# A change to a kernel

A Trainium2 kernel in raw Bass. Each change is traced through the code before it is run; then its result is given, and at the end why.

## The inputs

From the reference program:

~~~python
D_MODEL = 1024
BATCH = 1
SEQ = 256
DEPTH = 1
N_MEM = 256
EPS = 1e-6
HEAD_DIM = 64
DIL_PATTERNS = ((128, 1), (512, 4), (2048, 16))
N_GROUPS = len(DIL_PATTERNS)
ATTN_SLOTS = 4
ATTN_HEADS = N_GROUPS * ATTN_SLOTS
ATTN_WIDTH = ATTN_HEADS * HEAD_DIM
ATTN_OUT = ATTN_SLOTS * HEAD_DIM
ROT_DIM = HEAD_DIM // 4
ROPE_THETA = 500000.0
CONV_WIDTH = 768
CONV_K = 3
MEM_HEADS = 4
MEM_HEAD_DIM = 128
MEM_WIDTH = MEM_HEADS * MEM_HEAD_DIM
N_BRANCH = 3
IN_SIZES = (ATTN_WIDTH, ATTN_WIDTH, ATTN_WIDTH, CONV_WIDTH, CONV_WIDTH, CONV_WIDTH,
            MEM_WIDTH, N_BRANCH * D_MODEL)
IN_COLS = sum(IN_SIZES)
IN_SPLITS = tuple(int(c) for c in np.cumsum(IN_SIZES)[:-1])
N_EXPERT_GROUPS = 4
EXPERTS_PER_GROUP = 8
N_EXPERTS = N_EXPERT_GROUPS * EXPERTS_PER_GROUP
TOP_K = 2
EXPERT_FF = 512
MOE_BLOCK = 256
GRID_W = 64
CTX_LEN = 256
D_MIX = 2 * D_MODEL
SSD_WIDTH = D_MIX // 2
SSD_HEAD_DIM = 64
SSD_HEADS = SSD_WIDTH // SSD_HEAD_DIM
SSD_GROUPS = 2
SSD_STATE = 128
def setup_inputs(seed=0):
    out = dict(first_inputs(seed))
    for name, value in second_inputs(seed + 1).items():
        if name != "x":
            out[name + "_2"] = value
    return out
def setup_inputs(seed=0):
    import zlib
    import numpy as np
    out = dict(_drawn_inputs(seed))
    spreads = {}
    factors = {'g_mem': 8.0,
     'g_qn_attn': 6.019,
     'g_kn_attn': 4.198,
     'g_qn_mem': 8.0,
     'g_kn_mem': 4.044,
     'b_router_group': 23.408,
     'b_router_expert': 27.01,
     'ctx_2': 3.821,
     'c_ctx_2': 3.101,
     'b_ada_2': 3.05,
     'conv_b_ssd_2': 64.0,
     'd_skip_ssd_2': 64.0,
     'norm_w_ssd_2': 12.024,
     'norm_w_gdn_2': 2.727,
     'ln2_b_2': 2.856,
     'g_ffn': 3.724}
    for name, (base, spread) in spreads.items():
        noise = np.random.default_rng([zlib.crc32(name.encode()), seed]).standard_normal(out[name].shape)
        drawn = base * np.exp(spread * noise) if base else spread * noise
        out[name] = __import__('jax').numpy.asarray(drawn.astype(out[name].dtype))
    for name, factor in factors.items():
        out[name] = (out[name] * factor).astype(out[name].dtype)
    return out
~~~

## The kernel

This version passes the check below. Parts that the changes do not touch are left out, as marked.

~~~python
from contextlib import ExitStack
import concourse.bass as bass
import numpy as np
from concourse import mybir
F32 = mybir.dt.float32
I32 = mybir.dt.int32
ALU = mybir.AluOpType
ACT = mybir.ActivationFunctionType
AX = mybir.AxisListType
P = 128
D = 1024
KD = D // P
SEQ = 256
# ... lines 14 to 19 stand in the diff
EPS = 1e-6
LN_EPS = 1e-5
FAR = -1e30
# ... lines 23 to 25 left out
ROT = DH // 8
# ... lines 27 to 30 left out
CAP = 32
# ... lines 32 to 40 left out
SSD_HEADS, SSD_P, SSD_G, SSD_N = 16, 64, 2, 128
GDN_HEADS, GDN_DH = 8, 128
# ... lines 43 to 61 left out
        assert key not in self.at, key
# ... lines 63 to 72 left out
def expert_phases():
    phases = [("start", 0.0)]
    for e in range(EXPERTS):
# ... lines 76 to 79 left out
        if e % 4 == 1 and e // 4 + 1 < QUADS:
            phases.append((f"gather {e // 4 + 1}", 3.7))
        if e % 4 == 1 and e // 4:
# ... lines 83 to 99 stand in the diff
        if n == 1:
            phases.append(("decays", 1.0))
        if n == 3:
# ... lines 103 to 105 left out
    first = {"rows": 4.0, "gram": 4.0, "rep": 4.0, "kS": 10.0}
    return phases + [(f"{phase} {m}", first.get(phase, delta[phase]) if m == 0 else delta[phase])
                     for phase, m in delta_phases(range(4))]
def mixed_schedule():
    experts, context = expert_phases(), context_phases()
    total = sum(cost for _, cost in context)
    order, given, taken = [], 0.0, 0
    for i, (phase, _) in enumerate(experts):
# ... lines 114 to 122 left out
    before = ["in0", "in1", "in2", "in3", "in4", "in9", "mk0", "mk1"]
# ... lines 124 to 126 left out
    for stream, phase in schedule:
# ... lines 128 to 137 left out
    after = ["xb0", "xb1", "xb2", "k0", "k1", "v0", "v1", "q0", "q1", "gt0", "gt1", "z0", "z1"]
# ... lines 139 to 142 left out
def two_block_kernel(nc, a, out):
    before_experts, mixed_names, after_experts = weight_stream(SCHEDULE)
    ctx = ExitStack()
    with ctx:
# ... lines 147 to 154 left out
        ident, ones, upto, since, below, above, blk16, off_below, off_above, slot_row = (const[:, i, :] for i in range(10))
# ... lines 156 to 170 left out
        area = sb("area", [P, AREA])
# ... lines 172 to 199 left out
        S = at(28684, 3, 2, SEQ)
# ... lines 201 to 275 left out
        y_root = small(1, 768, NT, SSD_G)
# ... lines 277 to 287 left out
        qT = at(20096, GDN_HEADS, SEQ)
        y_ssd = at(12288, NT, D)
# ... lines 290 to 298 left out
        y_tmp = at(29568, 512)
        gate_silu = at(30080, NT, D)
        z_silu = at(32128, NT, D)
        ssd_gain = at(14336, D)
        def delta_buffers(wide, keys, triangle, MT_at, M2_at, U_at, T_at, K_at, QK_at, small_at):
            return {"spread": at(wide, 16, GDN_HEADS, 16), "rep": at(wide, 16, GDN_HEADS, 16), "XT": at(wide, GDN_HEADS, P),
                    "kT": at(keys, GDN_HEADS, P), "A": at(triangle, GDN_HEADS, P), "MT": at(MT_at, GDN_HEADS, P),
                    "M2T": at(M2_at, GDN_HEADS, P), "U": at(U_at, GDN_HEADS, P), "T": at(T_at, GDN_HEADS, P),
                    "M": at(K_at, GDN_HEADS, P), "k_rest": at(K_at, GDN_HEADS, P), "QK": [at(place, GDN_HEADS, P) for place in QK_at],
# ... lines 308 to 314 stand in the diff
        o_square = at(33152, D)
        yoT = at(8192, 2 * KD, SEQ)
        mod_rows = at(4096, 4, D)
# ... lines 318 to 324 left out
        order = TileOrder()
# ... lines 326 to 328 left out
        def wait_filled(eng, key):
            n, bank, _ = order.at[key]
            eng.wait_ge(filled, n + 1)
            return psum[:, bank, :]
        def drain_of(key):
            return drained[order.at[key][1]]
        def wait_drained(eng, key):
            _, bank, turn = order.at[key]
            eng.wait_ge(drained[bank], turn + 1)
        s = {name: sem(name) for name in (
# ... lines 339 to 345 left out
            "rest_gate_in", "rest_up_in", "rest_down_in", "rest_h2_turned", "rest_h2_ready", "dta_in", "xdt_ready",
            "x_ready", "x_scaled", "c_cleared", "c_cols_ready", "part_filled", "part_ready", "parts_ready",
            "out_done", "mod_in", "hctx_ready", "hlat_ready", "pads_ready", "conv_ready", "channels_ready", "abs_ready",
# ... lines 349 to 355 stand in the diff
            kind, i = name.rstrip("0123456789"), int(name[len(name.rstrip("0123456789")):] or 0)
            if name.startswith("w2"):
# ... lines 358 to 422 left out
        STEPS = ((0, 0, 0), (1, 0, 1), (0, 1, 1), (1, 1, 0), (0, 2, 2), (1, 2, 3), (0, 3, 3), (1, 3, 2))
        LATENT = range(4, 8)
        CHANNELS = ([(kind, i) for kind, n in (("xs", 8), ("bm", 2), ("k", 8), ("v", 8)) for i in range(n)],
# ... lines 426 to 432 stand in the diff
            if side and kind in ("bm", "cm", "q"):
                return {"bm": bmT, "cm": cmT, "q": qT}[kind][:, i, :]
# ... lines 435 to 477 left out
                nc.tensor.matmul(open_tile(("state", m, g)), bm[side][:, t, g * P:(g + 1) * P],
                                 x_rest[side][m % 2 if side == 0 else 0][:, g * 512:(g + 1) * 512],
                                 start=True, stop=True).then_inc(filled, 1)
        def gdn_pe(pe, steps, open_tile, transposes):
            for phase, m in delta_phases(steps):
                d, ci, c = STEPS[m]
                side, t = c // NT, c % NT
                tok, b, state = slice(t * P, (t + 1) * P), delta[side], gdn_state[d]
                def eight(key, h, lhs, rhs):
                    dst = open_tile((key, m, h))
                    for i in range(4):
                        last = nc.tensor.matmul(dst[:, i * P:(i + 1) * P], lhs(4 * h + i), rhs(4 * h + i), start=True, stop=True)
                    last.then_inc(filled, 1)
                def of(name):
                    return lambda head: b[name][:, head, :]
                if phase == "rows":
                    pe.wait_ge(s["kn_ready"], c + 1)
                    for h in range(2):
                        transposes(("gkT", m, h), [k_gdn[side][:, t, head * P:(head + 1) * P] for head in range(4 * h, 4 * h + 4)])
                    for h in range(2):
                        transposes(("gR", m, h), [cum[side][:, d, t, 16 + head:17 + head].to_broadcast([P, P])
                                                  for head in range(4 * h, 4 * h + 4)])
                if phase == "gram":
# ... lines 501 to 506 stand in the diff
                    pe.wait_ge(s["spread_ready"], m + 1)
                    columns = b["spread"].rearrange("p i h j -> p (i h j)")
                    for q in range(4):
                        nc.tensor.matmul(open_tile(("gRep", m, q)), blk16, columns[:, 512 * q:512 * q + 512],
                                         start=True, stop=True).then_inc(filled, 1)
                if phase == "kS" and ci:
                    for h in range(2):
                        wait_drained(pe, ("gS", m - 2, h))
                        eight("gK", h, of("kT"), lambda head: state[:, head, :])
                if phase == "M":
                    pe.wait_ge(s["XT_ready"], m + 1)
                    for h in range(2):
                        pe.wait_ge(s["off_ready"], 2 * m + h + 1)
                        eight("gM", h, of("XT"), of("A"))
                        eight("gMT", h, of("A"), of("XT"))
                if phase == "u":
                    for h in range(2):
                        if ci:
                            pe.wait_ge(s["r_ready"], 2 * (m - 2) + h + 1)
                            eight("gu", h, of("XT"), of("T"))
                        else:
                            pe.wait_ge(s["kv_ready"], 2 * m + h + 1)
                            eight("gu", h, of("XT"), of("U"))
                if phase == "M2":
                    for h in range(2):
                        wait_drained(pe, ("gM", m, h))
                        wait_drained(pe, ("gMT", m, h))
                        eight("gM2", h, of("M"), of("MT"))
                if phase == "t":
                    for h in range(2):
                        wait_drained(pe, ("gM2", m, h))
                        wait_drained(pe, ("gu", m, h))
                        eight("gT", h, of("M2T"), of("U"))
                if phase == "w":
# ... lines 541 to 552 stand in the diff
                        eight("gv", h, of("MT"), of("U"))
                if phase == "out":
                    for h in range(2):
                        wait_drained(pe, ("gv", m, h))
                        if side:
                            wait_drained(pe, ("gQK", m, h))
                            eight("go2", h, lambda head: b["QK"][m % 2][:, head, :], of("U"))
                        if ci < 3:
                            pe.wait_ge(s["k_rest_ready"], 2 * m + h + 1)
# ... lines 562 to 586 left out
        def second_block_pe(pe, open_tile, unit, used, transposes, product, tokens_by_weights, split_product):
# ... lines 588 to 604 left out
            def gate_tiles(steps_of):
                for kind, i, t in steps_of:
                    if t == 0:
                        gate_tiles.w, = unit(f"{kind}{i}")
# ... lines 609 to 614 stand in the diff
                    wait_drained(pe, ("turned", 1, n))
            for i, m in enumerate(LATENT):
                d, ci, c = STEPS[m]
                tok = slice((c - 2) * P, (c - 1) * P)
                dst = open_tile(("cb", m))
                for g in range(SSD_G):
                    last = nc.tensor.matmul(dst[:, g * P:(g + 1) * P], bmT[:, g, tok], cmT[:, g, tok], start=True, stop=True)
                last.then_inc(filled, 1)
                for q in range(4):
                    dst = open_tile(("ssd_rows", m, q))
                    for j in range(4):
                        last = nc.tensor.transpose(dst[:, j * P:(j + 1) * P],
                                                   cum[1][:, d, c - 2, 4 * q + j:4 * q + j + 1].to_broadcast([P, P]), ident)
                    last.then_inc(filled, 1)
                for g in range(SSD_G):
                    wait_drained(pe, ("state", m - 2, g))
# ... lines 631 to 637 stand in the diff
                    dst = open_tile(("y_inner", m, g))
                    for j in range(8):
                        h = 8 * g + j
# ... lines 641 to 651 left out
            def mod_sum(tile):
                pe.wait_ge(s["part_ready"], tile - MOD_FIRST + 1)
                if tile > MOD_FIRST:
                    pe.wait_ge(s["mod_drained"], tile - MOD_FIRST)
                nc.tensor.matmul(psum[:, 7, :], ad_pick[:, 0:1].to_broadcast([P, P]), ad_part, start=True, stop=True)\
                  .then_inc(s["mod_filled"], 1)
            def q_sums(t):
                pe.wait_ge(s["q_square_ready"], t + 1)
                dst = open_tile(("q_sums", t))
                for h in range(GDN_HEADS):
                    last = nc.tensor.matmul(dst[:, h:h + 1], q_square[:, h, :], ones[:, 0:1], start=True, stop=True)
# ... lines 663 to 669 stand in the diff
                        mod_sum(tile - 1)
                    if tile < 12:
                        mod_part(tile)
                if phase in ("M2 4", "M2 5"):
                    q_sums(int(phase[-1]) - 4)
            pe.wait_ge(s["y_ready"], NT * SSD_G)
            for src, rows in enumerate((y_ssd, o_gdn)):
                for t in ((0, 1), (1, 0))[src]:
                    if src:
                        pe.wait_ge(s["o_normed"], 2 - t)
# ... lines 680 to 705 left out
            for t in range(NT):
                pe.wait_ge(s["h_ffn_ready"], t + 1)
# ... lines 708 to 742 left out
        def cumulate_act(eng, side):
            eng.wait_ge(s["cum_ready"], side + 1)
            for rows in (cum_exp, total, rest):
                src = cum if rows is cum_exp else rows
                nc.scalar.activation(rows[side], src[side], ACT.Exp).then_inc(s["cum_exp"], 1)
# ... lines 748 to 774 left out
        def key_squares_act(eng, side):
# ... lines 776 to 778 left out
            for t in range(NT):
                for h in range(GDN_HEADS):
                    nc.scalar.activation(k_junk[side][:, t, h, :], k_gdn[side][:, t, h * P:(h + 1) * P],
                                         ACT.Square, accum_out=k_root[side][:, t, h:h + 1]).then_inc(s["k_sums"], 1)
        def gdn_act(eng, steps):
            for phase, m in delta_phases(steps):
# ... lines 785 to 810 left out
                if phase == "kS" and ci:
                    for h in range(2):
# ... lines 813 to 815 left out
                        for i in range(4):
                            head = 4 * h + i
                            ins = nc.scalar.activation(b["T"][:, head, :], src[:, i * P:(i + 1) * P], ACT.Copy,
                                                       scale=beta_cum[side][:, d, t, head:head + 1])
                        ins.then_inc(drain_of(("gK", m, h)), 1)
# ... lines 821 to 854 left out
        def second_block_act(eng, root, copy_out):
            columns_act(1, copy_out)
            decay_columns_act(eng, 1)
            for n in range(len(CHANNELS[1]) + 1):
# ... lines 859 to 861 left out
                    activate_act(eng, 1, n - 1)
                if n == 3:
                    decays_act(eng, 1)
# ... lines 865 to 874 stand in the diff
                if i == 0:
                    root(k_root[1])
            def part_out(tile):
                eng.wait_ge(s["part_filled"], tile - MOD_FIRST + 1)
# ... lines 879 to 885 stand in the diff
                    root(y_root)
                if phase == "u 6":
# ... lines 888 to 904 left out
        def decays_dve(eng, side, step, link):
# ... lines 906 to 910 left out
            v.tensor_tensor(raw[side][:, :, 32:48], src[:, :, 48:64],
                            gate_bias[:, 32:48].unsqueeze(1).to_broadcast([P, NT, 16]), ALU.add).then_inc(drain_of(("dta", side)), 1)
# ... lines 913 to 927 left out
        def cumulate_dve(eng, side, step):
# ... lines 929 to 933 left out
            v.tensor_tensor(rest[side], total[side], cum[side], ALU.subtract).then_inc(s["cum_ready"], 1)
        def beta_cum_dve(eng, side):
            eng.wait_ge(s["beta_ready"], side + 1)
            eng.wait_ge(s["cum_exp"], 3 * side + 3)
            for d in range(2):
                nc.vector.tensor_tensor(beta_cum[side][:, d, :, :], beta[side][:, :, 8 * d:8 * d + 8],
                                        cum_exp[side][:, d, :, 16:24], ALU.mult).then_inc(s["beta_cum_ready"], 1)
# ... lines 941 to 967 left out
        def ssd_state_dve(eng, m, link, spread):
            v = nc.vector
            d, ci, c = STEPS[m]
            side, t, state = c // NT, c % NT, ssd_state[STEPS[m][0]]
            for g in range(SSD_G):
                key = ("state", m, g)
                if ci:
# ... lines 975 to 977 left out
                    v.tensor_tensor(state[:, g, :], src, state[:, g, :], ALU.add).then_inc(drain_of(key), 1)
                else:
                    v.tensor_copy(state[:, g, :], wait_filled(eng, key)).then_inc(drain_of(key), 1)
        gdn_heads = lambda ap: ap.rearrange("p (h d) -> p h d", d=GDN_DH)
        def gdn_dve(eng, steps, link, spread):
            v = nc.vector
            for phase, m in delta_phases(steps):
# ... lines 985 to 990 left out
                if phase == "rows":
                    for which, clip in (("A", ALU.max), ("QK", ALU.min))[:1 + side]:
                        dst = b["A"] if which == "A" else b["QK"][m % 2]
                        for h, heads in halves:
                            src = four("gR", h)
                            for i in range(4):
                                ins = v.tensor_scalar(dst[:, 4 * h + i, :], src[:, i, :],
                                                      cum[side][:, d, t, 16 + 4 * h + i:17 + 4 * h + i], 0.0, ALU.subtract, clip)
                            if which == "A" and side:
                                ins.then_inc(s["gdn_clipped"], 1)
                            else:
                                ins.then_inc(drain_of(("gR", m, h)), 1)
                if phase == "gram":
                    for h, heads in halves:
                        eng.wait_ge(s["gdn_decay"], 2 * m + h + 1)
                        src = four("gKK", h)
                        for i in range(4):
                            head = 4 * h + i
                            ins = v.scalar_tensor_tensor(b["A"][:, head, :], src[:, i, :], beta[side][:, t, 8 * d + head:8 * d + head + 1],
                                                         b["A"][:, head, :], ALU.mult, ALU.mult)
                        ins.then_inc(drain_of(("gKK", m, h)), 1)
                    for h, heads in halves:
                        wait_drained(eng, ("gKK", m, h))
                    for q in range(4):
                        part = slice(32 * q, 32 * q + 32)
                        ins = v.tensor_copy(b["pairs"][part, :, :], b["A"][part, :, part])
                    link(ins)
                    link(v.tensor_scalar(b["rows"], b["pairs"][:, :, 0:16], odd_16[:, 0:1], None, ALU.mult))
                    link(v.scalar_tensor_tensor(b["rows"], b["pairs"][:, :, 16:32], odd_16[:, 1:2], b["rows"], ALU.mult, ALU.add))
                    if m not in (0, 4):
                        wait_filled(eng, ("gu", m - 1, 1))
# ... lines 1022 to 1031 stand in the diff
                        eng.wait_ge(s["kv_ready"], 2 * m + h + 1)
                        v.tensor_tensor(b["T"][:, heads, :], b["U"][:, heads, :], b["T"][:, heads, :], ALU.subtract).then_inc(s["r_ready"], 1)
# ... lines 1034 to 1040 stand in the diff
                if phase == "out":
                    for h, heads in halves:
                        if side:
                            dst = gdn_heads(o_gdn[:, t, 512 * h:512 * h + 512])
                            wait_drained(eng, ("go1", m, h))
# ... lines 1046 to 1048 left out
                        if ci < 3:
                            state, src = gdn_state[d][:, heads, :], four("gS", h)
                            if ci == 0:
                                v.tensor_copy(state, src).then_inc(drain_of(("gS", m, h)), 1)
                            else:
                                link(v.tensor_tensor(state, state, spread(total[side][:, d, t, 16 + 4 * h:20 + 4 * h], 4, P), ALU.mult))
                                v.tensor_tensor(state, src, state, ALU.add).then_inc(drain_of(("gS", m, h)), 1)
                yield f"{phase} {m}"
        def context_dve(eng, step, link, root_ask, root_take, spread):
# ... lines 1058 to 1074 left out
            for m in range(4):
# ... lines 1076 to 1080 left out
                if m == 0:
                    eng.wait_ge(s["k_sums"], NT * GDN_HEADS)
# ... lines 1083 to 1091 left out
        def second_block_dve(eng, step, link, root_mean, root_ask, root_take, square_sums, spread):
# ... lines 1093 to 1110 left out
                if is_turned(1, n):
                    wait_drained(eng, ("turned", 1, n))
# ... lines 1113 to 1118 stand in the diff
                if i == 0:
                    eng.wait_ge(s["k_sums"], 2 * NT * GDN_HEADS)
                    root_ask(k_root[1], 1.0)
                if i == 1:
                    root_take(k_root[1], "k_rooted")
                if i:
                    wait_filled(eng, ("y_inner", m - 1, 1))
                ins = v.tensor_tensor(ssd_heads(xdt), ssd_heads(xs[1][:, t, :]),
                                      spread(soft[1][:, t, 16 * d:16 * d + 16], SSD_HEADS, SSD_P), ALU.mult)
                ins.then_inc(s["xdt_ready"], 1)
                if ci < 3:
                    if i:
                        wait_filled(eng, ("state", m - 1, 1))
# ... lines 1132 to 1136 left out
                src = wait_filled(eng, key)[:, 0:2 * P].rearrange("p (g c) -> p g c", g=SSD_G)
                v.tensor_tensor(cb_mask, src, order_of, ALU.mult).then_inc(drain_of(key), 1)
                for q in range(4):
                    key = ("ssd_rows", m, q)
                    src = wait_filled(eng, key)
                    for j in range(4):
                        ins = v.tensor_scalar(att[:, q, j, :], src[:, j * P:(j + 1) * P],
                                              cum[1][:, d, t, 4 * q + j:4 * q + j + 1], 0.0, ALU.subtract, ALU.min)
                    ins.then_inc(drain_of(key), 1)
                for g in range(SSD_G):
# ... lines 1147 to 1151 left out
                    part = y_ssd[:, t, g * 512:(g + 1) * 512]
                    link(v.tensor_tensor(part, part, y_tmp, ALU.add))
                wait_drained(eng, ("cb", m))
                for q in range(4):
                    n += 1
                    eng.wait_ge(s["ssd_decay"], n)
# ... lines 1158 to 1163 stand in the diff
                    v.tensor_tensor(part, wait_filled(eng, key), part, ALU.add).then_inc(drain_of(key), 1)
                    wait_drained(eng, key)
                if ci < 3:
                    ssd_state_dve(eng, m, link, spread)
            def modulate(i):
                if i == MOD_FIRST:
                    eng.wait_ge(s["rows2_in"], 16)
                eng.wait_ge(s["mod_filled"], i - MOD_FIRST + 1)
# ... lines 1172 to 1185 stand in the diff
                v.scalar_tensor_tensor(y_ssd[:, t, part], y_ssd[:, t, part], y_root[:, t, g:g + 1],
                                       ssd_gain[:, part], ALU.mult, ALU.mult).then_inc(s["y_ready"], 1)
            def q_squares(t):
                v.tensor_tensor(q_square, qT[:, :, t * P:(t + 1) * P], qT[:, :, t * P:(t + 1) * P], ALU.mult)\
# ... lines 1190 to 1193 left out
            def o_squares(t):
                rows, junk = gdn_heads(o_gdn[:, t, :]), gdn_heads(o_square)
                link(v.tensor_tensor(junk, rows, rows, ALU.mult))
                link(v.tensor_reduce(o_root[:, t, :], junk, AX.X, ALU.add))
# ... lines 1198 to 1209 stand in the diff
                    root_take(y_root)
                    q_squares(1)
                if phase == "M 6":
                    for t in range(NT):
                        wait_drained(eng, ("q_sums", t))
                    root_ask(q_root, 1.0)
                if phase == "M 7":
# ... lines 1217 to 1224 left out
            eng.wait_ge(s["gate_gain"], NT)
# ... lines 1226 to 1229 left out
            for t in (1, 0):
                if t == 0:
                    root_take(o_root[:, 0, :])
                rows = gdn_heads(o_gdn[:, t, :])
                link(v.tensor_tensor(o_root[:, t, :], o_root[:, t, :], q_root[:, t, :], ALU.mult))
                link(v.tensor_tensor(rows, rows, spread(o_root[:, t, :], 8, GDN_DH), ALU.mult))
                v.tensor_tensor(o_gdn[:, t, :], o_gdn[:, t, :], gate_silu[:, t, :], ALU.mult).then_inc(s["o_normed"], 1)
            def residual(key, t, half, gate):
                part, tmp = slice(half * WIDE, (half + 1) * WIDE), ffn_tmp[:, half, :]
                v.tensor_tensor(tmp, wait_filled(eng, (key, t, half)), mod_rows[:, gate, part], ALU.mult)\
# ... lines 1240 to 1244 left out
            def layer_norm(ss, gain, then):
# ... lines 1246 to 1252 left out
                for t in range(NT):
                    if t == 0:
                        eng.wait_ge(s["norm_in"], 16 * 4)
                    link(v.scalar_tensor_tensor(x[:, t, :], x[:, t, :], ss[:, t:t + 1], norm_rows[:, gain, :], ALU.mult, ALU.mult))
                    then(t, v.tensor_tensor(x[:, t, :], x[:, t, :], norm_rows[:, gain + 1, :], ALU.add))
            def modulated(t, ins):
                link(ins)
                link(v.tensor_tensor(h_ffn[:, t, :], x[:, t, :], mod_rows[:, 2, :], ALU.mult))
                v.tensor_tensor(h_ffn[:, t, :], h_ffn[:, t, :], mod_rows[:, 1, :], ALU.add).then_inc(s["h_ffn_ready"], 1)
            eng.wait_ge(s["mod_drained"], 12 - MOD_FIRST)
# ... lines 1263 to 1276 left out
            layer_norm(stats[:, 8:10], 2, lambda t, ins: ins.then_inc(s["x_ready"], 1))
        def normed_keys_pool(eng, g, side):
            eng.wait_ge(s["k_rooted"], side + 1)
# ... lines 1280 to 1287 left out
            eng.wait_ge(s["beta_cum_ready"], 2 * side + 2)
        def gdn_pool(eng, g, steps, link):
            for phase, m in delta_phases(steps):
                d, ci, c = STEPS[m]
                side, t = c // NT, c % NT
                b = delta[side]
                halves = [(h, slice(4 * h, 4 * h + 4), slice(512 * h, 512 * h + 512)) for h in range(2)]
                by_head = lambda ap: ap.unsqueeze(2).to_broadcast([P, 4, P])
                by_row = lambda ap: ap.unsqueeze(1).to_broadcast([P, 4, P])
                if phase == "rows" and side:
                    for h, heads, dims in halves:
                        part = b["QK"][m % 2][:, heads, :]
                        eng.wait_ge(s["gdn_decayT"], 2 * (m - 4) + h + 1)
# ... lines 1301 to 1306 stand in the diff
                            wait_filled(eng, ("gS", m - 1, h))
                        g.tensor_tensor(b["U"][:, heads, :], gdn_heads(v_gdn[side][:, t, dims]),
                                        by_head(beta[side][:, t, 8 * d + 4 * h:8 * d + 4 * h + 4]), ALU.mult).then_inc(s["kv_ready"], 1)
                if phase == "M2" and ci < 3:
                    for h, heads, dims in halves:
                        wait_filled(eng, ("gM2", m, h))
                        g.tensor_tensor(b["k_rest"][:, heads, :], gdn_heads(k_gdn[side][:, t, dims]),
                                        by_head(rest[side][:, d, t, 16 + 4 * h:20 + 4 * h]), ALU.mult).then_inc(s["k_rest_ready"], 1)
                if phase == "rep":
                    eng.wait_ge(s["spread_ready"], m + 1)
                    for h, heads, dims in halves:
                        part = b["A"][:, heads, :]
                        g.tensor_tensor(part, part, by_row((off_below, off_above)[d]), ALU.mult).then_inc(s["off_ready"], 1)
                    rep, Y, tmp = b["rep"], b["Y"], b["step"]
                    link(g.tensor_copy(Y, unit_16.unsqueeze(2).to_broadcast([P, 16, GDN_HEADS])))
                    for q in range(4):
                        wait_drained(eng, ("gRep", m, q))
                    for j in (range(15), range(15, 0, -1))[d]:
# ... lines 1325 to 1336 stand in the diff
                yield f"channel{n}"
                if n == 1:
                    yield "decays"
# ... lines 1340 to 1351 left out
        def second_block_pool(eng, g, link):
# ... lines 1353 to 1359 left out
            g.memset(pad[0], 0.0).then_inc(s["pads_ready"], 1)
            interleave(experts_pool(), context_pool(eng, g, link))
            eng.wait_ge(s["hlat_ready"], NT)
# ... lines 1363 to 1373 stand in the diff
                        wait_drained(eng, ("gt", i, t))
                    g.tensor_tensor(gdn_heads(gate_silu[:, t, :]), gdn_heads(gate_silu[:, t, :]),
                                    gdn_gain[:, :].unsqueeze(1).to_broadcast([P, GDN_HEADS, GDN_DH]), ALU.mult)\
                     .then_inc(s["gate_gain"], 1)
            for h in range(2):
                wait_filled(eng, ("go2", 7, h))
            eng.wait_ge(s["kv_ready"], 16)
            for i, name in enumerate(("ln1_g_2", "ln1_b_2", "ln2_g_2", "ln2_b_2")):
                eng.dma_start(norm_rows[:, i, :], a[name][0].partition_broadcast(P)).then_inc(s["norm_in"], 16)
            eng.wait_ge(s["h_ffn_ready"], NT)
# ... lines 1384 to 1408 left out
        def rest_pe(pe):
            for bank in range(8):
                pe.wait_ge(drained[bank], order.used[bank])
# ... lines 1412 to 1423 left out
            with pe.Fori(0, EXPERTS) as i:
                for t in range(NT):
                    rows = slice(t * P, (t + 1) * P)
# ... lines 1427 to 1476 left out
        def experts_pe(pe, open_tile, unit, used, transposes):
# ... lines 1478 to 1486 left out
            def wide(e, part):
                q, rows = e // 4, slice(CAP * (e % 4), CAP * (e % 4) + CAP)
# ... lines 1489 to 1572 left out
        def experts_act(eng, copy_out):
            def y_out(e):
                q, rows = e // 4, slice(CAP * (e % 4), CAP * (e % 4) + CAP)
# ... lines 1576 to 1608 left out
        def experts_dve(eng):
            v = nc.vector
            def y_out(e):
                q, rows = e // 4, slice(CAP * (e % 4), CAP * (e % 4) + CAP)
# ... lines 1613 to 1617 left out
                v.tensor_copy(y_quad[rows, q % 2, 3 * 256:4 * 256], src[3 * CAP:4 * CAP, 0:256]).then_inc(drain_of(("y", e)), 1)
# ... lines 1619 to 1652 left out
        def _(pe):
# ... lines 1654 to 1666 left out
            def transposes(key, sources, banks=None):
                t = open_tile(key, banks)
                for j, src in enumerate(sources):
                    rows, width = src.shape
# ... lines 1671 to 1755 left out
            def scores(j):
# ... lines 1757 to 1766 left out
                for i in range(2):
                    if kind < 3:
                        head = 4 * kind + pair + 2 * i
# ... lines 1770 to 1778 left out
            def values(j):
# ... lines 1780 to 1790 left out
                for i in range(2):
                    head = (4 * kind if kind < 3 else 0) + pair + 2 * i
# ... lines 1793 to 2001 left out
        def _(eng):
            steps, roots = [0], [0]
            v = nc.vector
            def step(ins):
                steps[0] += 1
                ins.then_inc(s["dve_step"], 1)
            def link(ins):
                step(ins)
                eng.wait_ge(s["dve_step"], steps[0])
            def root_ask(ss, n, eps=EPS):
                roots[0] += 1
                v.tensor_scalar(ss, ss, 1.0 / n, eps, ALU.mult, ALU.add).then_inc(s["root_asked"], 1)
            def root_take(ss, signal=None):
                eng.wait_ge(s["root_done"], roots[0])
                ins = v.reciprocal(ss, ss)
                if signal:
                    ins.then_inc(s[signal], 1)
# ... lines 2019 to 2023 left out
            def square_sums(src, junk, ss):
                link(v.tensor_tensor_reduce(junk, src, src, 1.0, 0.0, ALU.mult, ALU.add, ss))
            def spread(ap, *shape):
# ... lines 2027 to 2066 left out
            eng.wait_ge(s["dve_step"], steps[0])
# ... lines 2068 to 2081 left out
            for t in range(NT):
# ... lines 2083 to 2094 left out
                eng.wait_ge(s["dve_step"], steps[0])
                x1, x2 = heads[:, :, 0:ROT], heads[:, :, ROT:2 * ROT]
                tmp = squares[:, :, 0:4 * ROT].rearrange("p h (f r) -> p f h r", f=4)
# ... lines 2098 to 2101 left out
                eng.wait_ge(s["dve_step"], steps[0])
                step(v.tensor_tensor(x1, tmp[:, 0, :, :], tmp[:, 1, :, :], ALU.subtract))
                eng.wait_ge(s["dve_step"], steps[0])
                v.tensor_tensor(x2, tmp[:, 2, :, :], tmp[:, 3, :, :], ALU.add).then_inc(s["qk_ready"], 1)
            for t in range(NT):
# ... lines 2107 to 2117 left out
                eng.wait_ge(s["dve_step"], steps[0])
                v.tensor_tensor(heads[:, 4:8, :], heads[:, 4:8, :],
                                mem_gain[:, 1, :].unsqueeze(1).to_broadcast([P, 4, MEM_DH]), ALU.mult).then_inc(s["qk_ready"], 1)
            def logits(j):
# ... lines 2122 to 2126 left out
                if kind < 3:
                    rows = mask[:, t if kind == 0 else kind + 1, :]
# ... lines 2129 to 2135 left out
            def outputs(j):
# ... lines 2137 to 2142 left out
                else:
# ... lines 2144 to 2147 left out
                    v.tensor_tensor(o_mem[:, t, :].rearrange("p (h d) -> p h d", h=4)[:, pair:pair + 3:2, :], src,
                                    spread(rden, 2, MEM_DH), ALU.mult).then_inc(drain_of(key), 1)
# ... lines 2150 to 2174 left out
            for t in range(NT):
# ... lines 2176 to 2178 left out
                eng.wait_ge(s["dve_step"], steps[0])
                v.tensor_tensor(e, low.unsqueeze(1).to_broadcast([P, 3, 4]), m, ALU.subtract).then_inc(s["peaks_ready"], 1)
# ... lines 2181 to 2190 left out
                eng.wait_ge(s["dve_step"], steps[0])
# ... lines 2192 to 2194 left out
            for branch in (1, 0, 2):
                for t in range(NT):
                    for half in range(2):
# ... lines 2198 to 2204 left out
                        else:
# ... lines 2206 to 2208 left out
                            if branch == 2:
                                eng.wait_ge(s["dve_step"], steps[0])
# ... lines 2211 to 2241 left out
            v.tensor_tensor(r_log, src[:, 0:72].rearrange("p (t c) -> p t c", t=NT),
                            router_b[:, :].unsqueeze(1).to_broadcast([P, NT, 36]), ALU.add).then_inc(drain_of("router"), 1)
# ... lines 2244 to 2246 left out
            v.tensor_tensor(r_tmp[:, 0, :, 0:4], groups, spread(peak, NT, 4), ALU.subtract).then_inc(s["gate_logits"], 1)
            def first_of(values, top, out, n, signal=None):
# ... lines 2249 to 2252 left out
                ins = v.tensor_tensor(out, out, spread(r_col[:, 1, :], NT, n), ALU.is_equal)
                if signal:
                    ins.then_inc(s[signal], 1)
# ... lines 2256 to 2264 left out
            eng.wait_ge(s["dve_step"], steps[0])
# ... lines 2266 to 2309 left out
        def _(eng):
            g, steps = nc.gpsimd, [0]
            def link(ins):
                steps[0] += 1
                ins.then_inc(s["pool_step"], 1)
                eng.wait_ge(s["pool_step"], steps[0])
# ... lines 2316 to 2353 left out
        def _(sp):
            def load(name):
                for dst, (src, tiles) in zip(unit_views(name), unit_source(name)):
                    rows = src if len(src.shape) == 3 else src.rearrange("(k p) n -> p k n", p=P)
# ... lines 2358 to 2398 left out
~~~

## The check

Each version is built for the chip and then run in the instruction-level simulator with its race detector on. The run must end, and the outputs must be finite and agree with the reference within bounds. A version can fail by a data race, a semaphore race, a deadlock, NaN or inf, wrong values, a read of memory that it has not written, or a refusal by the build. The simulator fills memory that was never written with NaN and refuses most reads of bytes that still belong to an earlier tile.

## Change 1, to the kernel above

~~~diff
--- before.py
+++ after.py
@@ -14,6 +14,7 @@
 NT = SEQ // P
 MAIN, FIVE, THREE = (0, 1, 2, 3, 4, 5), (0, 1, 2, 3, 4), (5, 6, 7)
 CTX_GAP = 3
+STATE_FREE = ("rows", "gram", "rep", "cross", "expand")
 SLOTS = 6
 SLOT = 2048
 WIDE = 512
@@ -83,17 +84,17 @@
             phases.append((f"scatter {e // 4 - 1}", 3.5))
     return phases + [("end", 5.0)]
 def delta_phases(steps):
-    order = [(phase, steps[0]) for phase in ("rows", "gram", "rep")]
+    order = [(phase, steps[0]) for phase in STATE_FREE]
     for m in steps:
-        for phase in ("kS", "M", "rows", "u", "M2", "gram", "t", "w", "rep", "x", "v", "out"):
-            if phase not in ("rows", "gram", "rep"):
+        for phase in ("kS", "M", "rows", "u", "M2", "gram", "t", "w", "rep", "x", "v", "cross", "out", "expand"):
+            if phase not in STATE_FREE:
                 order.append((phase, m))
             elif m + 1 in steps:
                 order.append((phase, m + 1))
     return order
 def context_phases():
     delta = {"rows": 2.4, "gram": 2.0, "rep": 3.6, "kS": 1.9, "M": 3.8, "u": 1.9, "M2": 1.9, "t": 1.9, "w": 1.9, "x": 1.9,
-             "v": 1.9, "out": 1.9}
+             "v": 1.9, "out": 1.9, "cross": 0.0, "expand": 0.0}
     phases = []
     for n in range(28):
         phases.append((f"channel{n}", 4.0 if CTX_GAP <= n < 26 else 0.5))
@@ -308,7 +309,7 @@
                     "rows": at(small_at, GDN_HEADS, 16), "Y": at(small_at + 128, 16, GDN_HEADS), "step": at(small_at + 256, 16, GDN_HEADS),
                     "pairs": at(small_at + 384, GDN_HEADS, 32)}
         delta = [delta_buffers(26592, 28640, 29664, 30688, 31712, 20096, 32736, 21120, (), 33760),
-                 delta_buffers(8192, 16000, 17024, 10240, 11264, 26240, 27264, 28288, (25216, 32128), 15360)]
+                 delta_buffers(8192, 16000, 17024, 10240, 11264, 25216, 27264, 28288, (26240, 32128), 15360)]
         unit_16, odd_16 = stats[:, 24:40], stats[:, 40:42]
         o_tmp = [at(27264 + 512 * h, 4, P) for h in range(2)]
         q_square = at(33152, GDN_HEADS, P)
@@ -349,7 +350,7 @@
             "abs_exp", "one_ready", "one_ln", "beta_raw", "beta_ready", "rate_ready", "log_a_ready", "cum_ready", "cum_exp",
             "x_rest_ready", "ssd_decay", "att_ready", "kn_ready", "q_square_ready",
             "gdn_clipped", "gdn_decay", "gdn_decayT", "gdn_masked", "gdn_maskedT", "n_ready",
-            "one_plus_n", "off_ready", "spread_ready", "XT_ready", "r_ready", "kv_ready", "k_rest_ready", "k_sums", "gate_gain", "k_rooted", "y_ready", "o_normed", "mod_filled", "mod_drained", "rows2_in", "norm_in", "h_ffn_ready", "beta_cum_ready",
+            "one_plus_n", "off_ready", "spread_ready", "XT_ready", "Y_ready", "r_ready", "kv_ready", "k_rest_ready", "k_sums", "gate_gain", "k_rooted", "y_ready", "o_normed", "mod_filled", "mod_drained", "rows2_in", "norm_in", "h_ffn_ready", "beta_cum_ready",
             "gain_in")}
         PIECES = {j: 2 + j for j in range(10)}
         def unit_source(name):
@@ -426,7 +427,7 @@
                     [(kind, i) for kind, n in (("xs", 8), ("bm", 2), ("cm", 2), ("k", 8), ("v", 8), ("q", 8)) for i in range(n)])
         TURNED = ("xs", "bm", "k", "v")
         MOD_FIRST = 4
-        MOD_PHASES = ["gram 4", "rep 4", "kS 4", "v 4", "v 5", "v 6", "u 7", "w 7", "v 7"]
+        MOD_PHASES = ["cross 4", "expand 4", "kS 4", "v 4", "v 5", "v 6", "u 7", "w 7", "v 7"]
         GATES = [(kind, i, t) for kind in ("gt", "z") for i in range(2) for t in range(NT)]
         def channel_out(side, n):
             kind, i = CHANNELS[side][n]
@@ -501,6 +502,7 @@
                     for h in range(2):
                         wait_drained(pe, ("gkT", m, h))
                         eight("gKK", h, of("kT"), of("kT"))
+                if phase == "cross":
                     for h in range(2 if side else 0):
                         eight("gQK", h, of("kT"), lambda head: qT[:, head, tok])
                 if phase == "rep":
@@ -541,12 +543,12 @@
                     for h in range(2):
                         wait_drained(pe, ("gT", m, h))
                         eight("gw", h, of("M2T"), of("T"))
-                    for h in range(2 if side else 0):
-                        eight("go1", h, lambda head: qT[:, head, tok], lambda head: state[:, head, :])
                 if phase == "x":
                     for h in range(2):
                         wait_drained(pe, ("gw", m, h))
                         eight("gx", h, of("M2T"), of("U"))
+                    for h in range(2 if side else 0):
+                        eight("go1", h, lambda head: qT[:, head, tok], lambda head: state[:, head, :])
                 if phase == "v":
                     for h in range(2):
                         wait_drained(pe, ("gx", m, h))
@@ -609,6 +611,7 @@
                     tokens_by_weights((kind, i, t), hB[1], t, gate_tiles.w)
                     if t == NT - 1:
                         used(f"{kind}{i}")
+            delta_steps = gdn_pe(pe, LATENT, open_tile, transposes)
             pe.wait_ge(s["cum_exp"], 6)
             for n in range(12):
                 if is_turned(1, n):
@@ -631,7 +634,14 @@
                 for g in range(SSD_G):
                     nc.tensor.matmul(open_tile(("y_state", m, g)), cmT[:, g, tok], ssd_state[d][:, g, :], start=True, stop=True)\
                       .then_inc(filled, 1)
-                gate_tiles(GATES[2 * i:2 * i + 2])
+                if i == 3:
+                    assert next(delta_steps) == "rows 4"
+                    gate_tiles(GATES[6:7])
+                    assert next(delta_steps) == "gram 4"
+                    gate_tiles(GATES[7:8])
+                    assert next(delta_steps) == "rep 4"
+                else:
+                    gate_tiles(GATES[2 * i:2 * i + 2])
                 pe.wait_ge(s["xdt_ready"], i + 1)
                 for g in range(SSD_G):
                     pe.wait_ge(s["att_ready"], 4 * i + 2 * g + 2)
@@ -663,7 +673,7 @@
                 last.then_inc(filled, 1)
             for bank in THREE:
                 pe.wait_ge(drained[bank], order.used[bank])
-            for phase in gdn_pe(pe, LATENT, open_tile, transposes):
+            for phase in delta_steps:
                 if phase in MOD_PHASES:
                     tile = MOD_FIRST + MOD_PHASES.index(phase)
                     if tile > MOD_FIRST:
@@ -865,10 +875,13 @@
                 if n == 8:
                     cumulate_act(eng, 1)
             key_squares_act(eng, 1)
+            delta_steps = gdn_act(eng, LATENT)
             for i, m in enumerate(LATENT):
                 for q in range(4):
                     wait_drained(eng, ("ssd_rows", m, q))
                     nc.scalar.activation(att[:, q, :, :], att[:, q, :, :], ACT.Exp).then_inc(s["ssd_decay"], 1)
+                if i == 3:
+                    assert next(delta_steps) == "rows 4"
                 for kind, half, t in GATES[2 * i:2 * i + 2]:
                     dst = {"z": z_silu, "gt": gate_silu}[kind]
                     copy_out((kind, half, t), dst[:, t, half * WIDE:(half + 1) * WIDE], func=ACT.Silu)
@@ -879,7 +892,7 @@
                 if tile > MOD_FIRST:
                     eng.wait_ge(s["mod_filled"], tile - MOD_FIRST)
                 nc.scalar.copy(ad_part, psum[:, 6, :]).then_inc(s["part_ready"], 1)
-            for phase in gdn_act(eng, LATENT):
+            for phase in delta_steps:
                 if phase in MOD_PHASES and MOD_FIRST + MOD_PHASES.index(phase) < 12:
                     part_out(MOD_FIRST + MOD_PHASES.index(phase))
                 if phase == "u 4":
@@ -1022,10 +1035,18 @@
                     rows = b["rows"].rearrange("p h j -> p (h j)")
                     v.tensor_tensor(b["spread"].rearrange("p i h j -> p i (h j)"), rows.unsqueeze(1).to_broadcast([P, 16, P]),
                                     unit_16.unsqueeze(2).to_broadcast([P, 16, P]), ALU.mult).then_inc(s["spread_ready"], 1)
+                if phase == "cross":
                     for h, heads in halves if side else ():
                         key, part = ("gQK", m, h), b["QK"][m % 2][:, heads, :]
                         eng.wait_ge(s["gdn_maskedT"], 2 * (m - 4) + h + 1)
                         v.tensor_tensor(part, four("gQK", h), part, ALU.mult).then_inc(drain_of(key), 1)
+                if phase == "expand":
+                    eng.wait_ge(s["Y_ready"], m + 1)
+                    for head in range(GDN_HEADS):
+                        ins = v.tensor_tensor(b["XT"][:, head, :].rearrange("p (g j) -> p g j", j=16),
+                                              b["Y"][:, :, head].unsqueeze(1).to_broadcast([P, 8, 16]),
+                                              blk16.rearrange("p (g j) -> p g j", j=16), ALU.mult)
+                    ins.then_inc(s["XT_ready"], 1)
                 if phase == "kS" and ci:
                     for h, heads in halves:
                         wait_drained(eng, ("gK", m, h))
@@ -1034,7 +1055,7 @@
                 for name, key, sign in (("w", "gw", ALU.add), ("x", "gx", ALU.add), ("v", "gv", ALU.subtract)):
                     for h, heads in halves if phase == name else ():
                         v.tensor_tensor(b["U"][:, heads, :], b["U"][:, heads, :], four(key, h), sign).then_inc(drain_of((key, m, h)), 1)
-                if phase == "w" and side:
+                if phase == "x" and side:
                     for h, heads in halves:
                         v.tensor_tensor(o_tmp[h], four("go1", h), spread(cum_exp[1][:, d, t, 16 + 4 * h:20 + 4 * h], 4, P), ALU.mult)\
                          .then_inc(drain_of(("go1", m, h)), 1)
@@ -1113,6 +1134,7 @@
             for t in range(NT):
                 step(v.tensor_tensor(ssd_heads(y_ssd[:, t, :]), ssd_heads(xs[1][:, t, :]), spread(d_skip[:, :], SSD_HEADS, SSD_P), ALU.mult))
             n = 0
+            delta_steps = gdn_dve(eng, LATENT, link, spread)
             for i, m in enumerate(LATENT):
                 d, ci, c = STEPS[m]
                 t = c - 2
@@ -1158,6 +1180,9 @@
                     v.tensor_tensor(att[:, q, :, :], att[:, q, :, :],
                                     cb_mask[:, q // 2, :].unsqueeze(1).to_broadcast([P, 4, P]), ALU.mult)\
                      .then_inc(s["att_ready"], 1)
+                if i == 3:
+                    assert next(delta_steps) == "rows 4"
+                    assert next(delta_steps) == "gram 4"
                 for g in range(SSD_G):
                     key = ("y_inner", m, g)
                     part = y_ssd[:, t, g * 512:(g + 1) * 512]
@@ -1172,14 +1197,12 @@
                 dst = mod_rows[:, (i - MOD_FIRST) // 2, (i % 2) * WIDE:(i % 2 + 1) * WIDE]
                 v.scalar_tensor_tensor(dst, psum[:, 7, :], 1.0 if i in (8, 9) else 0.0, dst, ALU.add, ALU.add)\
                  .then_inc(s["mod_drained"], 1)
-            def gated_y():
-                for t in range(NT):
-                    for i in range(2):
-                        wait_drained(eng, ("z", i, t))
-                    link(v.tensor_tensor(y_ssd[:, t, :], y_ssd[:, t, :], z_silu[:, t, :], ALU.mult))
-                    for g in range(SSD_G):
-                        square_sums(y_ssd[:, t, g * 512:(g + 1) * 512], y_tmp, y_root[:, t, g:g + 1])
-                root_ask(y_root, 512)
+            def gated_y(t):
+                for i in range(2):
+                    wait_drained(eng, ("z", i, t))
+                link(v.tensor_tensor(y_ssd[:, t, :], y_ssd[:, t, :], z_silu[:, t, :], ALU.mult))
+                for g in range(SSD_G):
+                    square_sums(y_ssd[:, t, g * 512:(g + 1) * 512], y_tmp, y_root[:, t, g:g + 1])
             def normed_y(t, g):
                 eng.wait_ge(s["gain_in"], 16)
                 part = slice(g * 512, (g + 1) * 512)
@@ -1198,12 +1221,16 @@
                 for _ in range(2):
                     link(v.tensor_tensor(o_root[:, t, :], o_root[:, t, :], q_root[:, t, :], ALU.mult))
                 root_ask(o_root[:, t, :], GDN_DH)
-            for phase in gdn_dve(eng, LATENT, link, spread):
+            for phase in delta_steps:
                 if phase in MOD_PHASES[1:]:
                     modulate(MOD_FIRST + MOD_PHASES.index(phase) - 1)
-                if phase == "rep 4":
-                    gated_y()
+                if phase == "cross 4":
+                    gated_y(0)
+                if phase == "expand 4":
                     q_squares(0)
+                if phase == "rows 5":
+                    gated_y(1)
+                    root_ask(y_root, 512)
                 if phase in ("M2 4", "M2 5"):
                     q_sums(int(phase[-1]) - 4)
                 if phase == "M 5":
@@ -1301,6 +1328,8 @@
                         g.tensor_tensor(part, part, by_row((upto, since)[d]), ALU.mult).then_inc(s["gdn_maskedT"], 1)
                 if phase == "kS":
                     for h, heads, dims in halves:
+                        if m == 4:
+                            wait_filled(eng, ("y_inner", 7, 1))
                         if m not in (0, 4):
                             wait_filled(eng, ("go2" if side else "gS", m - 1, h))
                         if 4 < m < 7:
@@ -1325,12 +1354,10 @@
                         left = (slice(j + 1, 16), slice(0, j))[d]
                         n = left.stop - left.start
                         link(g.tensor_tensor(tmp[:, 0:n, :], rep[:, left, :, j], Y[:, j:j + 1, :].to_broadcast([P, n, GDN_HEADS]), ALU.mult))
-                        link(g.tensor_tensor(Y[:, left, :], Y[:, left, :], tmp[:, 0:n, :], ALU.subtract))
-                    for head in range(GDN_HEADS):
-                        ins = g.tensor_tensor(b["XT"][:, head, :].rearrange("p (g j) -> p g j", j=16),
-                                              Y[:, :, head].unsqueeze(1).to_broadcast([P, 8, 16]),
-                                              blk16.rearrange("p (g j) -> p g j", j=16), ALU.mult)
-                    ins.then_inc(s["XT_ready"], 1)
+                        ins = g.tensor_tensor(Y[:, left, :], Y[:, left, :], tmp[:, 0:n, :], ALU.subtract)
+                        if n > 1:
+                            link(ins)
+                    ins.then_inc(s["Y_ready"], 1)
                 yield f"{phase} {m}"
         def context_pool(eng, g, link):
             for n in range(len(CHANNELS[0]) + 2):
@@ -1363,11 +1390,13 @@
             g.memset(pad[1], 0.0).then_inc(s["pads_ready"], 1)
             g.tensor_scalar(x[:, :, :], x[:, :, :], ALPHA, None, ALU.mult).then_inc(s["x_scaled"], 1)
             normed_keys_pool(eng, g, 1)
+            delta_steps = gdn_pool(eng, g, LATENT, link)
+            assert next(delta_steps) == "rows 4"
             wait_filled(eng, GATES[-1])
             eng.dma_start(mod_rows.rearrange("p i d -> p (i d)"), a["b_ada_2"][0, 2 * D:6 * D].partition_broadcast(P))\
                .then_inc(s["rows2_in"], 16)
             eng.dma_start(ssd_gain, a["norm_w_ssd_2"][0].partition_broadcast(P)).then_inc(s["gain_in"], 16)
-            for phase in gdn_pool(eng, g, LATENT, link):
+            for phase in delta_steps:
                 if phase in ("u 5", "u 6"):
                     t = int(phase[-1]) - 5
                     for i in range(2):
~~~

### Trace

1. Hunks in order.
- `STATE_FREE` adds phases "cross" and "expand".
- `delta_phases` and `context_phases` order them, at cost 0.
- `delta[1]`: U moves 26240→25216, QK[0] moves 25216→26240.
- Semaphore `Y_ready` is new.
- `MOD_PHASES` starts with "cross 4", "expand 4".
- PE: gQK moves from gram to cross. go1 moves from w to x. A shared generator `delta_steps` runs rows/gram/rep 4 inside SSD step i=3.
- ACT: rows 4 runs inside i=3.
- DVE: gQK drain is in cross, XT is built in expand, o_tmp is written in x, rows/gram 4 run inside i=3, `gated_y` is split by t, and `q_squares(0)` is at expand 4.
- Pool: U write for m=4 waits on y_inner 7, the XT build is removed, the last Y step signals `Y_ready`, and rows 4 runs before the wait on the gates.

2. Phase order. For LATENT = 4..7 the list begins rows 4, gram 4, rep 4, cross 4, expand 4. Then for m=4: kS 4, M 4, rows 5, u 4, M2 4, gram 5, t 4, w 4, rep 5, x 4, v 4, cross 5, out 4, expand 5. For m=7 nothing follows for STATE_FREE, since 8 is not in steps. Every generator yields in this order. The asserts match: PE takes rows, gram, rep; ACT takes rows; DVE takes rows, gram; Pool takes rows.

3. `Y_ready` counts. Pool increments once per "rep m", for m=0..3 in the context block and 4..7 in the second. DVE waits for `m + 1`: 1 at m=0, 5 at m=4, 8 at m=7. The Y loop for d=0 has j=0..14, n=15-j, so the last n is 1. For d=1 j=15..1, n=j, and the last is also 1. The unlinked instruction is exactly the last one, and it carries the increment. Counts agree.

4. Can Pool rewrite Y while DVE still expands it? Pool's next rep, rep m+1, waits for `spread_ready` m + 2, raised by DVE in gram m+1. On DVE, expand m comes before gram m+1 in the list, and the gram work passes several `link` waits before the spread increment. Closed by that increment. The reverse hazard, spread (same columns as XT) overwriting XT under a PE read, is held by `wait_filled(eng, ("gu", m - 1, 1))`.

5. Is the XT write legal and ordered against rep? XT side 1 covers 8192..9216, inside rep 8192..10240. Pool's last rep read comes before its `Y_ready` increment and DVE waits on it. Operands are SBUF of shapes [P, 8, 16], broadcast Y, and blk16, the same shapes the Pool used. PE waits `XT_ready, m + 1` in M. Closed.

6. Deadlock in i=3. DVE finishes the att products, then does rows 4: it needs gR from PE, opened before the gate tiles. ACT has issued its four exponentials and runs rows 4, which needs `gdn_clipped` from DVE. From ACT, DVE needs only `ssd_decay` before that, so ACT and DVE do not cross. DVE gram 4 needs gKK, issued by PE after gate tile 6 and after gkT is drained. PE rep 4 needs `spread_ready` 5, raised by DVE before it looks at y_inner. Pool rep 4 needs gRep drained, after ACT's gates. No cycle shows in the printed lines. Bank choice of `open_tile` is left out.

7. go1 and o_tmp. o_tmp at 27264 + 512h covers T (27264..28288). The gw matmuls read T in phase w. go1 is issued later on PE, in x, and the Trainium skill says matmuls complete in program order, so the fill of go1 implies gw is finished. The state it reads is updated in "out", later on DVE, which waits go1 drained. Closed.

8. U and QK swap. QK[0] is now 26240..27264 and U is 25216..26240. T starts at 27264, so neither overlaps it. U for m=4 waits `("y_inner", 7, 1)`. Which SSD buffers lie at those columns is left out, as are those at 8192, 15360, 16000 and 17024 used early.

9. The split of `gated_y`. It reads `z_silu[:, t, :]` with `z_silu = at(32128, NT, D)`: t=0 occupies 32128..33152, t=1 occupies 33152..34176. QK[1] is 32128..33152, written by DVE in rows 5. `gated_y(0)` runs at cross 4, earlier, with a link after its read. `gated_y(1)` follows rows 5 but reads only the upper half. QK[1] does not harm it.

10. What else sits on 33152..34176 between cross 4 and rows 5? `q_square = at(33152, GDN_HEADS, P)` has 8·128 = 1024 columns: 33152..34176, exactly z_silu for t=1. Its writer is `v.tensor_tensor(q_square, qT[:, :, t * P:(t + 1) * P], ...)` inside `q_squares(t)`. The new loop calls:
`if phase == "expand 4": q_squares(0)` and
`if phase == "rows 5": gated_y(1)`.
From step 2 expand 4 precedes kS 4, M 4 and rows 5. So DVE first overwrites z_silu t=1 with q squared, then multiplies `y_ssd[:, 1, :]` by it. Before the change the whole `gated_y()` came before `q_squares(0)`.

11. Does another write restore z_silu t=1? Its only printed writer is ACT `copy_out` for z tiles in steps i=2 and i=3. Could that land after q_square? DVE at expand 4 waits `Y_ready` 5. Pool reaches it after gRep 4 is drained. DVE's rep phase drains nothing and Pool cannot read PSUM, so ACT does, after its z copies in program order; the skill calls ACT strict FIFO. The silu values are therefore written first and lost. `wait_drained(eng, ("z", i, 1))` in `gated_y(1)` is already satisfied and restores nothing.

12. Kind of failure. The overwrite and the later read are both on DVE, with many semaphore waits between (kS, gram and others), so this is an ordered overwrite rather than a race. The bytes are in one large `area`, initialised and finite. q² is finite and nonnegative, so the product is finite. The squares in y_root are taken from the same wrong product and only rescale each row group; they cannot turn q² back into silu(z). All 128 tokens of t=1 get a wrong SSD gate, which `yoT` then carries into the output projection.

13. Remaining places. mod tiles: `MOD_PHASES[1:]` on DVE starts at expand 4 with tile 4, and PE's part for tile 4 is at cross 4, with its sum at expand 4; counts agree. `root_ask(y_root, 512)` at rows 5 precedes `root_take` at M 5.

14. Weighing. The clobber of z_silu t=1 by q_squares(0) happens on every schedule, since it is DVE program order. Unseen SSD buffer placement is only a possible race. The forecast is a run that ends with finite but wrong outputs.

Verdict before the run: it gives wrong values (chance of passing: 4 in 100).

### Result

The version failed with a data race.

~~~text
RaceCondition: Single-core race (core 0)
READ(area) without proper synchronization with prior op WRITE(area) which is DVE instruction #1167, but this READ is only synchronized with DVE instructions through #1166.
Prior Instruction I-10864 : DVE TensorTensor out=[dt.float32@area_set+33152:[[35760, 128], [1, 1024]]] in=[dt.float32@area_set+20096:[[35760, 128], [256, 8], [1, 128]], dt.float32@area_set+20096:[[35760, 128], [256, 8], [1, 128]]] op=AluOpType.mult  update:S[q_square_ready]++1
Current Instruction I-10895 : DVE TensorTensor wait:S[drained2]>=81 out=[dt.float32@area_set+13312:[[35760, 128], [1, 1024]]] in=[dt.float32@area_set+13312:[[35760, 128], [1, 1024]], dt.float32@area_set+33152:[[35760, 128], [1, 1024]]] op=AluOpType.mult  update:S[dve_step]++1
~~~

## Trying a fix

Step 10 found it: I-10864 is `q_squares(0)` at "expand 4", writing 33152; I-10895 is `gated_y(1)` at "rows 5", reading that as `z_silu` t=1. No wait covers DVE instruction #1167. A repair must finish the gate read before `q_square` replaces it.

~~~diff
--- before.py
+++ after.py
@@ -1227,9 +1227,8 @@
                 if phase == "cross 4":
                     gated_y(0)
-                if phase == "expand 4":
-                    q_squares(0)
                 if phase == "rows 5":
                     gated_y(1)
                     root_ask(y_root, 512)
+                    q_squares(0)
                 if phase in ("M2 4", "M2 5"):
                     q_sums(int(phase[-1]) - 4)
~~~

`gated_y(1)` links its read of `z_silu` before `q_squares(0)` writes those columns. PE first needs `q_square_ready` at M2 4, and DVE reaches rows 5 using only tiles PE fills earlier, so no cycle arises; the count stays the same. The split and the early phases remain. The risk is a second fault in left-out buffers or later phases that the first race hid, which seems modest. Chance of passing: 86 in 100.

The patched version passed the check.

The run confirms that `q_squares(0)` behind `gated_y(1)` clears the race within the bounds; no chip ran it. The patch cures the fault and gives up only the early place of `q_squares(0)`. The forecast's "using only tiles PE fills earlier" is too narrow: before `rows 5` the DVE also waits on Pool's `Y_ready` and `kv_ready`. The split and the early phases stay, and no run tested them alone.

## Why change 1 failed

The rule, from the message and the Trainium skill's page "VectorE: DVE Perf Modes", is that queue order does not make a read-after-write on one engine safe. Before the change the whole `gated_y()` ran ahead of `q_squares(0)`, and the `link` on its multiply completed the read of `z_silu` first.

A chip would be harmed too: by the code's order the squares replace the silu values before they are read. That is not run.

The trace in hindsight. Steps 10 and 11 found the right pair of instructions and the right overlap. Step 12 went wrong: "The overwrite and the later read are both on DVE, with many semaphore waits between (kS, gram and others), so this is an ordered overwrite rather than a race." It assumed that any wait between them orders them. The write carries only `.then_inc` on `q_square_ready`, and the printed wait on that name is on PE, in `q_sums`, reached at `M2 4`, after `rows 5`. The reader's `wait_drained` on `z` concerns ACT's copies. Neither covers the write's completion, so a race was to be forecast ahead of wrong values. Step 14 carries the error on: it calls unseen SSD buffer placement "only a possible race" and forecasts a run that ends.

Step 12 also named gram among what lies between; gram 5 comes after `rows 5`. The DVE's `kS` branch does run for m = 4, where `ci` is 2, but its printed waits are on the `gK` drains, which ACT raises, and on `kv_ready`, which Pool raises; neither is raised by the write of the squares. Step 4 holds. Step 8 left the SSD buffers' placement open; the patched version keeps those lines and passes.

To carry over. When splitting a routine moves a read past a write to an aliased buffer on the same VectorE queue, look before the read for a wait or an explicit drain that covers the write, for instance a wait on the count that the writing instruction raises, or on one that a later compute instruction of that queue raises. Without either the checker reports a race before any wrong value. Such a wait alone would not cure this change, since the read would then return the squares; the read has to finish before the write, as in the patch.
